# A change to a kernel

A Trainium2 kernel in raw Bass for eight cores. Each change is traced through the code before it is run; then its result is given, and at the end why.

## The inputs

From the reference program:

~~~python
D_MODEL = 1024
BATCH = 1
SEQ = 512
DEPTH = 1
HEAD_DIM = 64
SC_WIDTH = D_MODEL
SC_HEADS = SC_WIDTH // HEAD_DIM
SC_WIN = 3
SSM_WIDTH = D_MODEL
SSM_HEADS = SSM_WIDTH // HEAD_DIM
SSM_GROUPS = 2
SSM_STATE = 128
SSM_CONV = 4
SSM_CHUNK = 128
SSM_GN = SSM_GROUPS * SSM_STATE
SSM_CONV_DIM = SSM_WIDTH + 2 * SSM_GN
MIX_WIDTH = SC_WIDTH + SSM_WIDTH
IN_WIDTH = 3 * SC_WIDTH + SSM_WIDTH + SSM_CONV_DIM + SSM_HEADS
IN_SPLITS = [SC_WIDTH, 2 * SC_WIDTH, 3 * SC_WIDTH, 3 * SC_WIDTH + SSM_WIDTH,
             3 * SC_WIDTH + SSM_WIDTH + SSM_CONV_DIM]
PEER_HEADS = 8
PEER_NKEYS = 128
PEER_EXPERTS = PEER_NKEYS * PEER_NKEYS
PEER_TOPK = 16
PEER_DKEY = 256
PEER_HALF = PEER_DKEY // 2
PEER_BLOCK = 128
DEEPNORM_ALPHA = (2.0 * DEPTH) ** 0.25
DEEPNORM_BETA = (8.0 * DEPTH) ** -0.25
LN_EPS = 1e-5
RMS_EPS = 1e-6
kernel_name = "hymba_conv_ssd_peer_deepnorm_adaln"
_drawn_inputs = setup_inputs
def setup_inputs(seed: int = 0) -> dict:
    key = jax.random.key(seed)
    ks = jax.random.split(key, 24)
    f32 = jnp.float32
    nrm = lambda k, shp, s: jax.random.normal(k, shp, f32) * s
    dt0 = jnp.exp(jax.random.uniform(ks[9], (DEPTH, SSM_HEADS), f32, math.log(1e-3), math.log(1e-1)))
    return {
        "x": nrm(ks[0], (BATCH, SEQ, D_MODEL), 1.0),
        "c": nrm(ks[1], (BATCH, D_MODEL), 1.0),
        "w_cond": nrm(ks[2], (DEPTH, D_MODEL, 6 * D_MODEL), 0.2 * D_MODEL ** -0.5),
        "b_cond": nrm(ks[3], (DEPTH, 6 * D_MODEL), 0.02),
        "w_in": nrm(ks[4], (DEPTH, D_MODEL, IN_WIDTH), D_MODEL ** -0.5),
        "sc_conv_w": nrm(ks[5], (DEPTH, SC_WIN, SC_WIDTH), SC_WIN ** -0.5),
        "ssm_conv_w": nrm(ks[6], (DEPTH, SSM_CONV, SSM_CONV_DIM), SSM_CONV ** -0.5),
        "ssm_conv_b": nrm(ks[7], (DEPTH, SSM_CONV_DIM), 0.02),
        "dt_bias": dt0 + jnp.log(-jnp.expm1(-dt0)),
        "a_log": jnp.log(jax.random.uniform(ks[10], (DEPTH, SSM_HEADS), f32, 1.0, 16.0)),
        "d_skip": 1.0 + nrm(ks[11], (DEPTH, SSM_HEADS), 0.02),
        "sc_norm_w": 1.0 + nrm(ks[12], (DEPTH, SC_WIDTH), 0.02),
        "ssm_norm_w": 1.0 + nrm(ks[13], (DEPTH, SSM_WIDTH), 0.02),
        "w_out": nrm(ks[14], (DEPTH, MIX_WIDTH, D_MODEL), DEEPNORM_BETA * MIX_WIDTH ** -0.5),
        "ln1_g": 1.0 + nrm(ks[15], (DEPTH, D_MODEL), 0.02),
        "ln1_b": nrm(ks[16], (DEPTH, D_MODEL), 0.02),
        "w_query": nrm(ks[17], (DEPTH, D_MODEL, PEER_HEADS * PEER_DKEY), D_MODEL ** -0.5),
        "sub_keys1": nrm(ks[18], (DEPTH, PEER_HEADS, PEER_NKEYS, PEER_HALF), PEER_HALF ** -0.5),
        "sub_keys2": nrm(ks[19], (DEPTH, PEER_HEADS, PEER_NKEYS, PEER_HALF), PEER_HALF ** -0.5),
        "expert_u": nrm(ks[20], (DEPTH, PEER_EXPERTS, D_MODEL), D_MODEL ** -0.5),
        "expert_v": nrm(ks[21], (DEPTH, PEER_EXPERTS, D_MODEL), DEEPNORM_BETA),
        "ln2_g": 1.0 + nrm(ks[22], (DEPTH, D_MODEL), 0.02),
        "ln2_b": nrm(ks[23], (DEPTH, D_MODEL), 0.02),
    }
def setup_inputs(seed=0):
    import zlib
    import numpy as np
    out = dict(_drawn_inputs(seed))
    spreads = {}
    factors = {'d_skip': 2.868, 'ln2_g': 2.82, 'ln2_b': 2.909}
    for name, (base, spread) in spreads.items():
        noise = np.random.default_rng([zlib.crc32(name.encode()), seed]).standard_normal(out[name].shape)
        drawn = base * np.exp(spread * noise) if base else spread * noise
        out[name] = __import__('jax').numpy.asarray(drawn.astype(out[name].dtype))
    for name, factor in factors.items():
        out[name] = (out[name] * factor).astype(out[name].dtype)
    return out
~~~

## The kernel

This version passes the check below. Parts that the changes do not touch are left out, as marked.

~~~python
import math
from contextlib import ExitStack
import concourse.bass as bass
from concourse import mybir
F32 = mybir.dt.float32
F32R = mybir.dt.float32r
U32 = mybir.dt.uint32
ALU = mybir.AluOpType
ACT = mybir.ActivationFunctionType
AX_X = mybir.AxisListType.X
P = 128
CORES = 8
T, D = 512, 1024
TOK = T // CORES
WIN = T
OWN0 = WIN - TOK
KD = D // P
HD, SH, NG = 64, 16, 2
HPG = SH // NG
GW = HPG * HD
K_SC, K_SSM = 3, 4
SCR = TOK + K_SC - 1
KB = D // P
NXB = KB + NG
NXC = NXB + NG
C_COLS = TOK + K_SSM
PRIOR = 4
TT = PRIOR + 1
HEADS, TOPK, NKEYS = 8, 16, 128
HH = HEADS // 2
EXPERTS = NKEYS * NKEYS
LN_EPS, RMS_EPS = 1e-5, 1e-6
ALPHA = 2.0 ** 0.25
FLOOR = -3.0e38
RING = 10
EARLY = 4
C_RING = 4
CONSTS = 24
FIRST_PARAMS = 2
PARAMS = 9
SLOTS = 6
TILES = HH * TOPK
HALVED = 6
SC0 = NXC
Z0 = SC0 + 24
OUT0 = Z0 + 8
Q0 = OUT0 + 16
PIECES = Q0 + 4
UNITS = PIECES // 2 + 6
FIRST, SECOND, GATE1, SHIFT2, SCALE2, GATE2 = range(6)
AHEAD = 2 * KD
HELD_FROM = RING - AHEAD // 2
ORDER = (0, 1, 2, 3, 4, 5, 6, 10, 7, 11, 8, 9)
ROW_TILES = (2, 4, 34, 36)
XA_AFTER, KEYS_AFTER = 16, 29
def slot_of(n):
    return (n - EARLY) % RING
def use_of(n):
    return (n - EARLY) // RING + 1
def layer(nc, a, out):
    with ExitStack() as ctx:
        def sb(name, shape, dt=F32):
            return ctx.enter_context(nc.sbuf_tensor(name, shape, dt))
        def sem(name):
            return ctx.enter_context(nc.semaphore(name))
        banks = ctx.enter_context(nc.psum_tensor("banks", [P, 8, 512], F32))
        bank = [banks[:, i, :] for i in range(8)]
        raw = sb("weights", [P, RING, 2 * D])
        csum = sb("cond_sums", [P, 3, D])
        g1, g2 = sb("gate1_rows", [P, GW]), sb("gate2_rows", [P, GW])
        ident, ones, grp = sb("identity", [P, P]), sb("ones", [P, P]), sb("head_mean", [P, P])
        after, upto = sb("later_tokens", [P, P]), sb("tokens_up_to", [P, TOK])
        both, apart = sb("mean_of_halves", [P, P]), sb("half_difference", [P, P])
# ... lines 74 to 88 left out
        cum, ecum = sb("cums", [P, HPG]), sb("exp_cums", [P, HPG])
# ... lines 90 to 99 left out
        def region(*turns):
            def size(turn):
                return sum(4 * math.prod(shape[1:]) for _, shape, _ in turn)
            longest = max(range(len(turns)), key=lambda i: size(turns[i]))
            held = {}
            for i, turn in enumerate(turns):
                if i != longest:
                    with ExitStack() as passing:
                        held[i] = [passing.enter_context(nc.sbuf_tensor(*t)) for t in turn]
            held[longest] = [sb(*t) for t in turns[longest]]
            return [held[i] for i in range(len(turns))]
        (xT, early), \
            (xde, y, xtok, xdt, state, csb, prod, bsb, conv, ysq, ysc, rs, ymix, btm, cbm), \
            (uv,) = region(
                [("xT", [P, KD, WIN], F32), ("early_weights", [P, EARLY, 2 * D], F32)],
                [("x_weighted", [P, 2, D], F32), ("y", [P, GW], F32), ("x_tokens", [P, GW], F32),
                 ("x_dt", [P, GW], F32), ("state", [P, D], F32),
# ... lines 117 to 121 left out
        (xbT, cT), (keys, u2T, scores, qsb, qT, st, rest, val, idx, idf, tv, pos, pof, picks, gsum) = region(
            [("xb_channels", [P, NXB, WIN], F32), ("c_channels", [P, NG, TOK], F32)],
            [("keys", [P, 2 * HEADS, NKEYS], F32), ("u2_T", [P, KD, TOK], F32),
# ... lines 125 to 128 left out
             ("pair_index_f", [P, 2, TOPK], F32), ("picks", [P, 2, TOPK], F32), ("gate_sum", [P, 2], F32)])
        (craw,), (lnr, lnsrc) = region([("cond_raw", [P, C_RING, D], F32)],
                                       [("ln_rows", [P, 4, GW], F32), ("ln_row_halves", [NG, 4, GW], F32)])
        xd = sb("u2_twice", [P, D])
        (acc,), (xa,) = region([("conv_sums", [P, 2, WIN], F32)], [("residual", [P, GW], F32)])
        uo = sb("u1_own", [P, KD, SCR])
        (decay,), (dtr_rows,) = region([("decay", [P, HPG, TOK], F32)], [("dt_rows", [P, WIN], F32)])
        zs = xde[:, 0, 0:GW]
        dtr = dtr_rows[:, :]
        w_loaded = [sem(f"w_loaded{i}") for i in range(RING)]
        e_loaded = [sem(f"early_loaded{i}") for i in range(EARLY)]
        h_loaded = [sem(f"held_cond_loaded{i}") for i in range(AHEAD)]
        c_loaded = [sem(f"cond_loaded{i}") for i in range(C_RING)]
        x_loaded = [sem(f"xT_loaded{i}") for i in range(2)]
        gathered = [sem(f"gathered{i}") for i in range(SLOTS)]
        s = {n: sem(n) for n in (
            "c_in", "first_in", "par_in", "hrows_in", "b_gates_in", "row_mm", "row_out", "xa_in", "keys_in", "rows_in",
            "stored", "consts", "cact", "cond_used", "cond_mm", "cond_out", "tap", "gate_mm", "gate_out",
            "u1", "own", "piece", "queries",
            "conv", "xbc", "dtr_mm", "dtr_out", "dt_mm", "dt_x", "dt_exp", "dt_w", "dt_ln", "adt", "E_mm", "E_exp",
            "wgt", "cumrow_mm", "seg", "decay", "cum", "ecum", "z_out", "xt_mm", "xde", "bt_out", "st_mm", "state",
            "xo_mm", "xo_out", "xdt", "cb_mm", "cbm", "weights", "yoff_mm", "ydiag_mm", "yoff_out", "gated", "ysum",
            "yln", "yrstd", "ynorm", "yT_mm", "yT", "c_out", "prod", "b_out", "pT_mm", "bT_mm", "pT_out", "ysc",
            "ysq", "mean_mm", "mean_ln", "rstd", "sc_done", "xa_scaled",
            "stats", "var", "ln_ln", "ln_rstd", "shift", "normed", "zT_mm", "u2T", "dup_mm", "xd",
            "q_out", "qT_mm", "qT", "sc_mm", "scores", "shifted", "gexp", "eidx", "dot", "gelu", "diag", "tile_mm",
            "sum_mm", "pair_mm", "scaled", "chain")}
        def summed_at(p):
            return HALVED // 2 + p // 2 + 1 if p < HALVED else p + 1
        def cols(c):
            return slice(c * P, min((c + 1) * P, OWN0)) if c < PRIOR else slice(OWN0, WIN)
        def width(c):
            return cols(c).stop - cols(c).start
        def heads(ap):
            return ap.rearrange("p (h d) -> p h d", d=HD)
        def half(h):
            return slice(h * TOK, (h + 1) * TOK)
        def per_head(ap, n):
            return ap.unsqueeze(2).to_broadcast([n, ap.shape[1], HD])
        def unit(n):
            return early[:, n, :] if n < EARLY else raw[:, slot_of(n), :]
        def piece(q):
            return unit(q // 2)[:, (q % 2) * D:(q % 2 + 1) * D]
        def load_unit(eng, n):
            done = e_loaded[n] if n < EARLY else w_loaded[slot_of(n)]
            eng.dma_start(unit(n), a["w_all"][n]).then_inc(done, 16)
        def cond_unit(i):
            if i < AHEAD:
                return raw[:, HELD_FROM + i // 2, (i % 2) * D:(i % 2 + 1) * D]
            return craw[:, (i - AHEAD) % C_RING, :]
        def cond_signal(i):
            if i < AHEAD:
                return h_loaded[i], 16
            return c_loaded[(i - AHEAD) % C_RING], 16 * ((i - AHEAD) // C_RING + 1)
        def load_cond(eng, first, n):
            for i in range(first, first + n):
                if i >= AHEAD + C_RING:
                    eng.wait_ge(s["cond_used"], i - C_RING + 1)
                eng.dma_start(cond_unit(i), a["w_cond"][i]).then_inc(cond_signal(i)[0], 16)
        def unit_wait(eng, n):
            if n < EARLY:
                eng.wait_ge(e_loaded[n], 16)
            else:
                eng.wait_ge(w_loaded[slot_of(n)], 16 * use_of(n))
        with nc.Block() as block:
            @block.sync
            def _(sp):
                sp.dma_start(cact[:, 0, :], a["cT"]).then_inc(s["c_in"], 16)
                def load_x(h):
                    ks = slice(4 * h, 4 * h + 4)
                    sp.dma_start(xT[:, ks, :], a["xT"][:, ks, :]).then_inc(x_loaded[h], 16)
                load_cond(sp, 0, KD)
                load_x(0)
                load_unit(sp, 0)
                load_unit(sp, 1)
                load_cond(sp, KD, KD)
                load_x(1)
                for n in range(2, UNITS):
                    if n >= EARLY + RING:
                        sp.wait_ge(s["piece"], NXC if n - RING in (4, 5) else 2 * (n - RING) + 2)
                    elif n >= EARLY:
                        sp.wait_ge(s["cond_used"], AHEAD + 1 + 3 * (n - EARLY) // 2)
                    load_unit(sp, n)
                    if n == EARLY:
                        for g, which in ((g1, GATE1), (g2, GATE2)):
                            for h in range(2):
                                first = which * D + h * GW
                                sp.dma_start(g[half(h), :], a["b_cond"][0, first:first + GW].partition_broadcast(TOK))\
                                    .then_inc(s["b_gates_in"], 16)
                    if n == XA_AFTER:
                        sp.wait_ge(s["xbc"], NXC)
                        for h in range(2):
                            sp.dma_start(xa[half(h), :], a["x_own"][:, h * GW:(h + 1) * GW]).then_inc(s["xa_in"], 16)
                    if n == KEYS_AFTER:
                        sp.wait_ge(s["yoff_mm"], 1)
                        sp.dma_start(keys[:, :, :], a["keysT"]).then_inc(s["keys_in"], 16)
                sp.wait_ge(s["cond_used"], 6 * KD)
                for r, name in enumerate(("ln1_g", "ln1_b", "ln2_g", "ln2_b")):
                    for h in range(2):
                        sp.dma_start(lnsrc[h:h + 1, r, :], a[name][:, h * GW:(h + 1) * GW]).then_inc(s["rows_in"], 16)
                sp.wait_ge(s["scaled"], 1)
                sp.dma_start(out[:, 0:GW], xa[half(0), :]).then_inc(s["stored"], 16)
                sp.wait_ge(s["stored"], 32)
            @block.gpsimd
            def _(pool):
                links = [0]
                def const(ins):
                    links[0] += 1
                    ins.then_inc(s["consts"], 1)
                    pool.wait_ge(s["consts"], links[0])
                for t, v in ((ident, 0.0), (ones, 1.0), (after, 1.0), (grp, 0.0)):
                    const(pool.memset(t[:, :], v))
                const(pool.memset(upto[:, :], 1.0))
                const(pool.memset(dtb[:, :, :, :], 0.0))
                const(pool.memset(dtr_rows[:, :], 0.0))
                for h in range(2):
                    const(pool.memset(grp[h * HD:(h + 1) * HD, h * HD:(h + 1) * HD], 1.0 / HD))
                const(pool.affine_select(out=ident[:, :], in_=ident[:, :], compare_op=ALU.not_equal, fill=1.0, base=0,
                                         pattern=[[-1, P]], channel_multiplier=1))
                const(pool.affine_select(out=after[:, :], in_=after[:, :], compare_op=ALU.is_gt, fill=0.0, base=0,
                                         pattern=[[-1, P]], channel_multiplier=1))
                for h in range(2):
                    const(pool.affine_select(out=upto[half(h), :], in_=upto[half(h), :], compare_op=ALU.is_ge, fill=0.0,
                                             base=0, pattern=[[1, TOK]], channel_multiplier=-1))
                const(pool.memset(half_of[:, :], 1.0))
                const(pool.affine_select(out=half_of[:, :], in_=half_of[:, :], compare_op=ALU.is_ge, fill=0.0, base=0,
                                         pattern=[[1, P]], channel_multiplier=-TOK))
                const(pool.affine_select(out=half_of[:, :], in_=half_of[:, :], compare_op=ALU.is_ge, fill=0.0,
                                         base=TOK - 1, pattern=[[-1, P]], channel_multiplier=TOK))
                const(pool.tensor_tensor(sel[:, :], ident[:, 0:TOK], ident[:, TOK:P], ALU.add))
                twice = sel[:, :].unsqueeze(1).to_broadcast([P, 2, TOK])
                const(pool.tensor_scalar(both[:, :].rearrange("p (h t) -> p h t", h=2), twice, 0.5, None, ALU.mult))
                for h, sign in enumerate((1.0, -1.0)):
                    const(pool.tensor_scalar(apart[half(h), :], both[half(h), :], sign, None, ALU.mult))
                const(pool.tensor_tensor(sel_dt[:, :], ident[:, 0:SH], ident[:, 32:32 + SH], ALU.add))
                const(pool.tensor_tensor(sel_dt[:, :], sel_dt[:, :], ident[:, 64:64 + SH], ALU.add))
                const(pool.tensor_tensor(sel_dt[:, :], sel_dt[:, :], ident[:, 96:96 + SH], ALU.add))
                const(pool.iota(iota[:, :], [[1, TOPK]], base=0, channel_multiplier=0,
                                allow_small_or_imprecise_dtypes=True))
                assert links[0] == CONSTS
                pool.wait_ge(s["cond_used"], AHEAD)
                load_cond(pool, AHEAD, 6 * KD - AHEAD)
                for i in range(TILES):
                    j, k = i // TOPK, i % TOPK
                    if k % 8 == 0:
                        pool.wait_ge(s["eidx"], 2 * j + k // 8 + 1)
                    if i >= SLOTS:
                        pool.wait_ge(s["tile_mm"], i - SLOTS + 1)
                    pool.indirect_dma_start(uv[:, i % SLOTS, :], None, a["uv"],
                                            bass.IndirectOffsetOnAxis(ap=eidx[:, j, k:k + 1], axis=0))\
                        .then_inc(gathered[i % SLOTS], 16)
            @block.scalar
            def _(act):
                for tile, name in ((bcond[:, :], "b_condT"), (halo[:, :, :], "halo")):
                    act.dma_start(tile, a[name]).then_inc(s["first_in"], 16)
                act.wait_ge(s["c_in"], 16)
                act.activation(cact[:, 1, :], cact[:, 0, :], ACT.Silu).then_inc(s["cact"], 1)
                act.wait_ge(s["cond_used"], KD)
                for tile, name in ((wdt[:, :, :], "w_dt"), (ssw[:, :, :], "ssm_conv_wT"), (ssb[:, :], "ssm_conv_bT"),
                                   (valid[:, :], "valid"), (scw[:, :, :], "sc_conv_wT"), (scn[:, :], "sc_norm_wT"),
# ... lines 289 to 295 left out
                def pieces_done(n):
                    act.wait_ge(s["piece"], n)
                def last_tap(p, m):
                    n = WIN if m < NXB else TOK
                    first = 0 if m < NXB else C_COLS - TOK
                    act.activation(acc[:, p % 2, 0:n], bank[m % HALVED][:, first:first + n], ACT.Copy,
                                   scale=ssw[:, m, K_SSM - 1:K_SSM]).then_inc(s["tap"], 1)
                def silu(p, m):
                    act.wait_ge(s["conv"], p + 1)
                    o = xbT[:, m, :] if m < NXB else cT[:, m - NXB, :]
                    act.activation(o, acc[:, p % 2, 0:WIN if m < NXB else TOK], ACT.Silu, bias=ssb[:, m:m + 1])\
                        .then_inc(s["xbc"], 1)
# ... lines 308 to 327 left out
                def bt_copy(c):
                    act.wait_ge(s["xt_mm"], c + 1)
                    if c:
                        act.wait_ge(s["st_mm"], c)
                    act.activation(btm[0:width(c), :], bank[7][0:width(c), 256:512], ACT.Copy).then_inc(s["bt_out"], 1)
                act.preload_act_table_set("natural_log_exp_and_others")
                act.wait_ge(s["E_mm"], 1)
                act.wait_ge(s["cum"], 1)
                act.activation(expE[:, :, :], bank[7][:, 128:128 + PRIOR * SH]
                               .rearrange("p (c h) -> p c h", h=SH), ACT.Exp).then_inc(s["E_exp"], 1)
                act.activation(ecum[:, :], bank[7][:, 192:192 + HPG], ACT.Exp).then_inc(s["ecum"], 1)
                act.wait_ge(s["seg"], 1)
                act.activation(decay[:, :, :], decay[:, :, :], ACT.Exp).then_inc(s["decay"], 1)
                def sc_rstd(h):
                    act.wait_ge(s["mean_mm"], h + 1)
                    if h:
                        act.wait_ge(s["sc_done"], h)
                    r2 = rs[:, :, :].rearrange("p j t -> p (j t)")
                    act.activation(r2, bank[(6, 2)[h]][:, 0:4 * TOK], ACT.Ln, bias=eps[:, 0:1]).then_inc(s["mean_ln"], 1)
                    act.wait_ge(s["mean_ln"], h + 1)
                    act.activation(r2, r2, ACT.Exp, scale=-0.5).then_inc(s["rstd"], 1)
                def sc_square(h):
                    act.wait_ge(s["ysc"], h + 1)
                    act.activation(ysq[:, :, :], ysc[:, :, :], ACT.Square).then_inc(s["ysq"], 1)
                def c_copy(h):
                    if h:
                        act.wait_ge(s["prod"], h)
                    act.activation(csb[:, :], bank[(2, 6)[h]][0:SCR, :], ACT.Copy).then_inc(s["c_out"], 1)
                def b_copy(h):
                    if h:
                        act.wait_ge(s["bT_mm"], h)
                    act.activation(bsb[:, :], bank[6][:, :], ACT.Copy).then_inc(s["b_out"], 1)
# ... lines 360 to 391 left out
                def ln_rstd(i):
                    act.wait_ge(s["var"], i + 1)
                    act.activation(rstd[:, i:i + 1], var[:, i:i + 1], ACT.Ln, bias=eps[:, 1:2]).then_inc(s["ln_ln"], 1)
                    act.wait_ge(s["ln_ln"], i + 1)
                    act.activation(rstd[:, i:i + 1], rstd[:, i:i + 1], ACT.Exp, scale=-0.5).then_inc(s["ln_rstd"], 1)
# ... lines 397 to 400 left out
                def queries_out(j):
                    if j == 0:
                        act.wait_ge(s["piece"], PIECES)
                    else:
                        act.wait_ge(s["queries"], j)
                        act.wait_ge(s["qT_mm"], j)
                    act.activation(qsb[:, :], bank[1][:, :], ACT.Copy).then_inc(s["q_out"], 1)
                def queries_T_out(j):
                    act.wait_ge(s["qT_mm"], j + 1)
                    if j:
                        act.wait_ge(s["sc_mm"], j)
                    act.activation(qT[:, :, :], bank[7][:, 256:512].rearrange("p (m t) -> p m t", t=TOK), ACT.Copy)\
                        .then_inc(s["qT"], 1)
                def scores_out(j):
                    act.wait_ge(s["sc_mm"], j + 1)
                    act.activation(scores[:, j, :], bank[0][:, 0:2 * NKEYS], ACT.Copy).then_inc(s["scores"], 1)
                def gate_exp(j):
                    act.wait_ge(s["shifted"], j + 1)
                    act.activation(gates[:, j, :], gates[:, j, :], ACT.Exp, accum_out=gsum[:, 0:1]).then_inc(s["gexp"], 1)
# ... lines 420 to 450 left out
            def _(dve):
                links = [0]
                def link(ins):
                    links[0] += 1
                    ins.then_inc(s["chain"], 1)
                    dve.wait_ge(s["chain"], links[0])
                link(dve.memset(eps[:, 0:1], RMS_EPS))
                link(dve.memset(eps[:, 1:2], LN_EPS))
                def cond_units(first, n):
                    for i in range(first, first + n):
# ... lines 461 to 463 left out
                        if k == 0 and g >= 3:
                            dve.wait_ge(*((s["cond_mm"], 1), (s["cond_mm"], 2), (s["gate_mm"], 2))[g - 3])
                        if k == 0:
                            ins = dve.tensor_scalar(o, w, cact[:, 1, 0:1], None, ALU.mult)
                        else:
                            ins = dve.scalar_tensor_tensor(out=o, in0=w, scalar=cact[:, 1, k:k + 1], in1=o,
                                                           op0=ALU.mult, op1=ALU.add)
                        ins.then_inc(s["cond_used"], 1)
                        dve.wait_ge(s["cond_used"], i + 1)
                def half_columns(h):
                    dve.wait_ge(s["cond_mm"], h + 1)
                    dve.wait_ge(s["first_in"], 16 * FIRST_PARAMS)
                    o, summed, b = (t[:, 0:2 * KD].rearrange("p (a k) -> p a k", a=2)[:, :, 4 * h:4 * h + 4]
                                    for t in (cond, bank[7], bcond))
                    dve.tensor_tensor(o, summed, b, ALU.add).then_inc(s["cond_out"], 1)
                    dve.wait_ge(s["cond_out"], h + 1)
                    link(dve.tensor_scalar(o[:, 1, :], o[:, 1, :], 1.0, None, ALU.add))
                def gate_rows(g, n, o):
                    dve.wait_ge(s["b_gates_in"], 64)
                    dve.wait_ge(s["gate_mm"], n)
                    dve.scalar_tensor_tensor(out=g[:, :], in0=o[:, :], scalar=1.0, in1=g[:, :],
                                             op0=ALU.add, op1=ALU.add).then_inc(s["gate_out"], 1)
# ... lines 486 to 508 left out
                def dt_before_exp():
                    dve.wait_ge(s["hrows_in"], 48)
                    dve.wait_ge(s["dt_mm"], 1)
                    b7 = bank[7][:, 48:48 + TT * SH].rearrange("p (c h) -> p c h", h=SH)
                    link(dve.tensor_tensor(dtb[:, 0], b7, hrows[:, 0:1, :].to_broadcast([P, TT, SH]), ALU.add))
                    link(dve.tensor_scalar(dtb[:, 5], dtb[:, 0], -1.0, None, ALU.mult))
                    dve.tensor_tensor(dtb[:, 1], dtb[:, 0], dtb[:, 5], ALU.min).then_inc(s["dt_x"], 2)
                def dt_before_log():
                    dve.wait_ge(s["dt_exp"], 2)
                    dve.tensor_scalar(dtb[:, 3], dtb[:, 2], 1.0, None, ALU.add).then_inc(s["dt_w"], 1)
                    dve.wait_ge(s["dt_w"], 1)
# ... lines 520 to 536 left out
                def segments():
                    dve.wait_ge(s["cumrow_mm"], 1)
                    link(dve.tensor_tensor(decay[:, :, :], bank[0][:, :].rearrange("p (h t) -> p h t", t=TOK),
                                           cum[:, :].unsqueeze(2).to_broadcast([P, HPG, TOK]), ALU.subtract))
                    dve.tensor_scalar(decay[:, :, :], decay[:, :, :], 0.0, None, ALU.min).then_inc(s["seg"], 1)
                units = (0, 1, 0, 1, 0, 2, 1, 2, 1, 2, 2, 0)
# ... lines 543 to 549 left out
                    elif p == 8:
                        dt_before_log()
                        dt_end()
                gate_rows(g1, 2, bank[6])
                dve.wait_ge(s["E_mm"], 1)
                dve.tensor_copy(cum[:, :], bank[7][:, 192:192 + HPG]).then_inc(s["cum"], 1)
                dve.wait_ge(s["cum"], 1)
                segments()
                dve.wait_ge(s["E_exp"], 1)
                dve.tensor_tensor(wgt[:, :, :], dt[:, 0:PRIOR, :], expE[:, :, :], ALU.mult).then_inc(s["wgt"], 1)
                dve.wait_ge(s["wgt"], 1)
                def fold_scale():
                    dve.wait_ge(s["cond_mm"], 3)
                    link(dve.scalar_tensor_tensor(out=cond[:, 32:40], in0=bank[3][:, 32:40], scalar=1.0, in1=bcond[:, 32:40],
                                                  op0=ALU.add, op1=ALU.add))
                    dve.tensor_tensor(fold[:, 0, :], ln1c[:, 0, :], cond[:, 32:40], ALU.mult)
                    link(dve.tensor_tensor(fold[:, 1, :], ln1c[:, 1, :], cond[:, 32:40], ALU.mult))
                def fold_shift():
                    dve.wait_ge(s["cond_mm"], 4)
                    link(dve.tensor_tensor(cond[:, 24:32], bank[7][:, 24:32], bcond[:, 24:32], ALU.add))
                    link(dve.tensor_tensor(fold[:, 1, :], fold[:, 1, :], cond[:, 24:32], ALU.add))
                def x_weighted(c):
                    dve.wait_ge(s["xt_mm"], c + 1)
                    if c == 0:
                        dve.wait_ge(s["own"], 1)
                        dve.wait_ge(s["piece"], SC0)
                    if c >= 2:
                        dve.wait_ge(s["st_mm"], c - 1)
                    n = width(c)
                    for g in range(NG):
                        ins = dve.tensor_tensor(heads(xde[0:n, c % 2, g * GW:(g + 1) * GW]), heads(bank[g][0:n, :]),
                                                per_head(wgt[0:n, c, g * HPG:(g + 1) * HPG], n), ALU.mult)
                    ins.then_inc(s["xde"], 1)
                def product(h):
                    dve.wait_ge(s["piece"], SC0 + 12 * h + 8)
                    dve.wait_ge(s["c_out"], h + 1)
                    if h:
                        dve.wait_ge(s["pT_mm"], h)
                    dve.tensor_tensor(prod[:, :], bank[(3, 2)[h]][0:SCR, :], csb[:, :], ALU.mult).then_inc(s["prod"], 1)
# ... lines 589 to 605 left out
                def short_norm(h):
                    dve.wait_ge(s["rstd"], h + 1)
                    dve.wait_ge(s["ysq"], h + 1)
                    w = scn[:, 4 * h:4 * h + 4].unsqueeze(2).to_broadcast([P, 4, TOK])
                    link(dve.tensor_tensor(ysc[:, :, :], ysc[:, :, :], w, ALU.mult))
                    dve.tensor_tensor(ymix[:, 4 * h:4 * h + 4, :], ysc[:, :, :], rs[:, :, :], ALU.mult)\
                        .then_inc(s["sc_done"], 1)
# ... lines 613 to 633 left out
                cond_units(41, 1)
                dve.wait_ge(s["ecum"], 1)
                dve.wait_ge(s["yoff_mm"], 1)
                dve.tensor_tensor(heads(y[:, :]), heads(bank[4][:, :]), per_head(ecum[:, :], P), ALU.mult)\
# ... lines 638 to 661 left out
                def half_stats(i, rows):
                    link(dve.bn_stats(stats[:, i, :], rows))
                    dve.bn_aggr(mv[:, i, :], stats[:, i, :]).then_inc(s["stats"], 1)
                def variance(i):
                    dve.wait_ge(s["pair_mm"], i + 1)
                    link(dve.tensor_copy(mvd[:, i, :], bank[5][:, 0:3]))
                    dve.scalar_tensor_tensor(out=var[:, i:i + 1], in0=mvd[:, i, 2:3], scalar=mvd[:, i, 2:3],
                                             in1=mvd[:, i, 1:2], op0=ALU.mult, op1=ALU.add).then_inc(s["var"], 1)
                def mean_shift(i):
                    dve.wait_ge(s["ln_rstd"], i + 1)
                    dve.scalar_tensor_tensor(out=shift[:, i:i + 1], in0=mvd[:, i, 0:1], scalar=-1.0,
                                             in1=rstd[:, i:i + 1], op0=ALU.mult, op1=ALU.mult).then_inc(s["shift"], 1)
# ... lines 674 to 682 left out
                def by_step(ap, i):
                    return ap.rearrange("p (h j) t -> p h j t", h=2)[:, :, 2 * i:2 * i + 2, :]
# ... lines 685 to 692 left out
                def by_set(ap):
                    return ap.rearrange("p (w n) -> p w n", n=NKEYS)
                def best_keys(j, picks8, source):
                    for w in range(2):
                        ins = dve.max(val[:, w, picks8], source[:, w, :])
                    link(ins)
                    for w in range(2):
                        ins = dve.max_index(idx[:, w, picks8], val[:, w, picks8], source[:, w, :])
                    link(ins)
                    link(dve.tensor_copy(idf[:, :, picks8], idx[:, :, picks8]))
                def pair_sums(n):
                    square = [P, n, n]
                    link(dve.tensor_tensor(st[:, 0:n * n].rearrange("p (k b) -> p k b", b=n),
                                           val[:, 0, 0:n].unsqueeze(2).to_broadcast(square),
                                           val[:, 1, 0:n].unsqueeze(1).to_broadcast(square), ALU.add))
# ... lines 708 to 729 left out
                def search_first(j):
                    dve.wait_ge(s["scores"], j + 1)
                    best_keys(j, FIRST8, by_set(scores[:, j, :]))
                    pair_sums(8)
                    best_pairs(j, FIRST8, st[:, 0:64], 8)
                def search_keys(j):
                    for w in range(2):
                        ins = dve.match_replace(by_set(rest[:, :])[:, w, :], val[:, w, FIRST8], by_set(scores[:, j, :])[:, w, :],
                                                FLOOR)
                    link(ins)
                    best_keys(j, LAST8, by_set(rest[:, :]))
                    pair_sums(TOPK)
                def search_last(j):
                    link(dve.match_replace(st[:, :], tv[:, FIRST8], st[:, :], FLOOR))
                    best_pairs(j, LAST8, st[:, :], TOPK)
                    dve.tensor_tensor(gates[:, j, :], tv[:, :], tv[:, 0:1].to_broadcast([P, TOPK]), ALU.subtract)\
                        .then_inc(s["shifted"], 1)
                def gate_end(j):
                    dve.wait_ge(s["gexp"], j + 1)
                    link(dve.reciprocal(gsum[:, 1:2], gsum[:, 0:1]))
                    link(dve.tensor_scalar(gates[:, j, :], gates[:, j, :], gsum[:, 1:2], None, ALU.mult))
# ... lines 751 to 754 left out
                def act_of_token(i):
                    if i % TOPK == 0:
                        gate_end(i // TOPK)
                    dve.wait_ge(s["gelu"], i + 1)
                    if i >= 2:
                        dve.wait_ge(s["tile_mm"], i - 1)
                    dve.tensor_scalar(diag[:, i % 2, :], sel[:, :], acol[:, i:i + 1],
                                      gates[:, i // TOPK, i % TOPK:i % TOPK + 1], ALU.mult, ALU.mult)\
                        .then_inc(s["diag"], 1)
# ... lines 764 to 786 left out
                link(dve.tensor_tensor(xa[:, :], g2[:, :], xa[:, :], ALU.add))
                half_stats(1, xa[:, :])
                dve.wait_ge(s["row_out"], 4)
                variance(1)
                link(dve.scalar_tensor_tensor(out=g2[:, :], in0=xa[:, :], scalar=mvd[:, 1, 0:1], in1=lnr[:, 2, :],
                                              op0=ALU.subtract, op1=ALU.mult))
                dve.wait_ge(s["ln_rstd"], 2)
                dve.scalar_tensor_tensor(out=xa[:, :], in0=g2[:, :], scalar=rstd[:, 1:2], in1=lnr[:, 3, :],
                                         op0=ALU.mult, op1=ALU.add).then_inc(s["scaled"], 1)
            @block.tensor
            def _(pe):
                pe.wait_ge(s["consts"], CONSTS)
                def cond_columns(g, o=7):
                    pe.wait_ge(s["cond_used"], KD * (g + 1))
                    for i in range(KD):
                        c = (i // 4) * KD + 4 * g + i % 4 if g < GATE1 else KD * g + i
                        ins = pe.matmul(bank[o][:, c:c + 1], csum[:, g % 3, i * P:(i + 1) * P], ones[:, 0:1],
                                        start=True, stop=True)
                    ins.then_inc(s["cond_mm"], 1)
                def gate_halves(g, o):
                    pe.wait_ge(s["cond_used"], KD * (g + 1))
                    for h in range(2):
                        pe.matmul(o[half(h), :], ones[:, 0:TOK], csum[:, g % 3, h * GW:(h + 1) * GW],
                                  start=True, stop=True).then_inc(s["gate_mm"], 1)
                def half_tiles(q, tiles=(0, 1)):
                    unit_wait(pe, q // 2)
# ... lines 813 to 822 left out
                def xbc_tile(m):
                    unit_wait(pe, m // 2)
                    pe.wait_ge(s["conv"], m - HALVED + 1)
                    ts = slice(0, WIN) if m < NXB else slice(WIN - C_COLS, WIN)
                    for k in range(KD):
                        ins = pe.matmul(bank[m % HALVED][:, 0:ts.stop - ts.start], piece(m)[:, k * P:(k + 1) * P],
                                        xT[:, k, ts], start=(k == 0), stop=(k == KD - 1))
                    ins.then_inc(s["piece"], 1)
                def token_pieces(q0, o, rows):
                    for i in range(4):
                        unit_wait(pe, (q0 + i) // 2)
                        for kk in range(2):
                            k = 2 * i + kk
                            ins = pe.matmul(o[0:rows, :], uo[:, k, SCR - rows:], piece(q0 + i)[:, kk * 512:(kk + 1) * 512],
                                            start=(k == 0), stop=(k == KD - 1))
                        ins.then_inc(s["piece"], 1)
                def paired_unit(n, o, left, k0):
                    unit_wait(pe, n)
                    for kk in range(4):
                        ins = pe.matmul(o[half(kk % 2), :], left[:, k0 + kk, :], unit(n)[:, kk * 512:(kk + 1) * 512],
                                        start=(k0 + kk < 2), stop=(k0 + kk >= KD - 2))
                    return ins
                def gate_units(i, done):
                    for h in range(2):
                        unit_wait(pe, Z0 // 2 + 2 * h + i)
                    for kk in range(4):
                        k = 4 * i + kk
                        for h in range(2):
                            ins = pe.matmul(bank[6][half(h), :], uo[:, k, SCR - TOK:],
                                            unit(Z0 // 2 + 2 * h + i)[:, kk * 512:(kk + 1) * 512],
                                            start=(k == 0), stop=(k == KD - 1))
                    ins.then_inc(s["piece"], done)
                def paired_pieces(q0, o):
                    for i in range(2):
                        paired_unit(q0 // 2 + i, o, uo[:, :, SCR - TOK:], 4 * i).then_inc(s["piece"], 2)
                def dt_rows():
                    pe.wait_ge(s["par_in"], 16 * PARAMS)
                    for k in range(KD):
                        first = 32 * (k % 4)
                        ins = pe.matmul(bank[6][first:first + SH, :], wdt[:, k, :], xT[:, k, :], start=(k < 4), stop=(k >= 4))
                    ins.then_inc(s["dtr_mm"], 1)
                def dt_tokens():
                    pe.wait_ge(s["dtr_out"], 1)
                    for c in range(PRIOR):
                        pe.matmul(bank[7][:, 48 + c * SH:48 + (c + 1) * SH], dtr[:, c * P:(c + 1) * P], sel_dt[:, :],
                                  start=True, stop=True)
                    for h in range(2):
                        ins = pe.matmul(bank[7][half(h), 48 + PRIOR * SH:48 + TT * SH], dtr[:, OWN0:], sel_dt[:, :],
                                        start=True, stop=True)
                    ins.then_inc(s["dt_mm"], 1)
# ... lines 873 to 889 left out
                def decay_rows():
                    pe.wait_ge(s["conv"], ORDER.index(6) + 1)
                    for r in range(HPG):
                        for g in range(NG):
                            h = g * HPG + r
                            ins = pe.matmul(bank[0][half(g), r * TOK:(r + 1) * TOK],
                                            adt[0:TOK, PRIOR, h:h + 1].to_broadcast([TOK, TOK]), upto[0:TOK, :],
                                            start=True, stop=True)
                    ins.then_inc(s["cumrow_mm"], 1)
# ... lines 899 to 917 left out
                def x_tokens(c):
                    pe.wait_ge(s["xbc"], NXC)
                    if c:
                        pe.wait_ge(s["xde"], c)
                        pe.wait_ge(s["bt_out"], c)
                    else:
                        pe.wait_ge(s["seg"], 1)
                        pe.wait_ge(s["cum"], 1)
                        pe.wait_ge(s["E_exp"], 1)
                        pe.wait_ge(s["ecum"], 1)
                    n = width(c)
                    for j in range(KB):
                        pe.transpose(bank[j // 4][0:n, (j % 4) * P:(j % 4 + 1) * P], xbT[:, j, cols(c)], ident[:, :])
                    for g in range(NG):
                        ins = pe.transpose(bank[7][0:n, 256 + g * P:256 + (g + 1) * P], xbT[:, KB + g, cols(c)], ident[:, :])
                    ins.then_inc(s["xt_mm"], 1)
                def state_sum(c):
                    if c == 0:
                        pe.wait_ge(s["conv"], NXC)
                    pe.wait_ge(s["xde"], c + 1)
                    pe.wait_ge(s["bt_out"], c + 1)
                    n = width(c)
                    for g in range(NG):
                        ins = pe.matmul(bank[4 + g][:, :], btm[0:n, g * P:(g + 1) * P], xde[0:n, c % 2, g * GW:(g + 1) * GW],
                                        start=(c == 0), stop=(c == PRIOR - 1))
                    ins.then_inc(s["st_mm"], 1)
                def own_tokens():
                    pe.wait_ge(s["xde"], PRIOR)
                    for j in range(4):
                        for g in range(NG):
                            ins = pe.matmul(bank[0][half(g), j * P:(j + 1) * P], xbT[:, 4 * g + j, OWN0:], ident[:, :],
                                            start=True, stop=True)
                    ins.then_inc(s["xo_mm"], 1)
                    pe.wait_ge(s["bt_out"], PRIOR)
                    pe.wait_ge(s["xbc"], NXC)
                    for g in range(NG):
                        ins = pe.matmul(bank[7][half(g), 256:256 + TOK], xbT[:, KB + g, OWN0:], cT[:, g, :],
                                        start=True, stop=True)
                    ins.then_inc(s["cb_mm"], 1)
                def product_T(h):
                    pe.wait_ge(s["prod"], h + 1)
                    for j in range(4):
                        ins = pe.transpose(bank[2][:, j * SCR:(j + 1) * SCR], prod[:, j * P:(j + 1) * P],
                                           ident[0:SCR, 0:SCR])
                    ins.then_inc(s["pT_mm"], 1)
                def b_T(h):
                    pe.wait_ge(s["b_out"], h + 1)
                    for j in range(4):
                        ins = pe.matmul(bank[3][:, j * TOK:(j + 1) * TOK], bsb[:, j * P:(j + 1) * P], sel[:, :],
                                        start=True, stop=True)
                    ins.then_inc(s["bT_mm"], 1)
                def head_means(h):
                    pe.wait_ge(s["b_out"], h + 1)
                    pe.wait_ge(s["ysq"], h + 1)
                    pe.matmul(bank[(6, 2)[h]][:, 0:4 * TOK], grp[:, :], ysq[:, :, :].rearrange("p j t -> p (j t)"),
                              start=True, stop=True).then_inc(s["mean_mm"], 1)
                pe.wait_ge(s["own"], 1)
                pe.wait_ge(s["conv"], ORDER.index(8) + 1)
                token_pieces(SC0, bank[2], SCR)
                decay_rows()
                pe.wait_ge(s["conv"], ORDER.index(9) + 1)
                token_pieces(SC0 + 4, bank[3], SCR)
                x_tokens(0)
                pe.wait_ge(s["gate_out"], 1)
                paired_pieces(SC0 + 8, bank[6])
                state_sum(0)
                x_tokens(1)
                product_T(0)
                b_T(0)
                token_pieces(SC0 + 12, bank[6], SCR)
                state_sum(1)
                x_tokens(2)
                pe.wait_ge(s["c_out"], 2)
                head_means(0)
                pe.wait_ge(s["pT_out"], 1)
# ... lines 993 to 1001 left out
                for g in range(NG):
                    ins = pe.matmul(bank[4][half(g), :], cT[:, g, :], state[:, g * GW:(g + 1) * GW], start=True, stop=True)
                ins.then_inc(s["yoff_mm"], 1)
                pe.wait_ge(s["ysc"], 1)
# ... lines 1006 to 1009 left out
                for r in range(HPG):
                    for g in range(NG):
                        ins = pe.matmul(bank[0][half(g), r * HD:(r + 1) * HD], decay[half(g), r, :],
                                        xdt[half(g), r * HD:(r + 1) * HD], start=True, stop=True)
                ins.then_inc(s["ydiag_mm"], 1)
                pe.wait_ge(s["b_out"], 2)
# ... lines 1016 to 1018 left out
                def out_unit(n):
                    unit_wait(pe, OUT0 // 2 + n)
                    pe.wait_ge(*((s["sc_done"], 1), (s["sc_done"], 2), (s["yT"], 1), (s["yT"], 2))[n // 2])
                    for p in range(2):
                        for h in range(2):
                            ins = pe.matmul(bank[4][half(h), :], ymix[:, 2 * n + p, :],
                                            unit(OUT0 // 2 + n)[:, p * D + h * GW:p * D + (h + 1) * GW],
                                            start=(n + p == 0), stop=(n == KD - 1 and p == 1))
                    ins.then_inc(s["piece"], 2)
                pe.wait_ge(s["yoff_out"], 1)
                for n in range(KD):
                    out_unit(n)
                    if n == 2:
                        pe.wait_ge(s["ynorm"], 1)
                        for j in range(4):
                            ins = pe.transpose(bank[0][:, j * P:(j + 1) * P], y[:, j * P:(j + 1) * P], ident[:, :])
                        ins.then_inc(s["yT_mm"], 1)
                def halves_together(i):
                    pe.wait_ge(s["stats"], i + 1)
                    pe.matmul(bank[5][:, 0:2], both[:, :], mv[:, i, :], start=True, stop=True)
                    pe.matmul(bank[5][:, 2:3], apart[:, :], mv[:, i, 0:1], start=True, stop=True).then_inc(s["pair_mm"], 1)
                cond_columns(SCALE2, 3)
                halves_together(0)
                cond_columns(SHIFT2)
                pe.wait_ge(s["normed"], 1)
                for j in range(4):
                    ins = pe.transpose(bank[6 * (j // 2)][:, j % 2 * P:(j % 2 + 1) * P], xa[:, j * P:(j + 1) * P], ident[:, :])
                    if j % 2:
                        ins.then_inc(s["zT_mm"], 1)
                def queries(j):
                    if j:
                        pe.wait_ge(s["q_out"], j)
                    for i in range(2):
                        unit_wait(pe, Q0 // 2 + 2 * j + i)
                    for i in range(2):
                        if not j:
                            pe.wait_ge(s["u2T"], i + 1)
                        for u in range(2):
                            for p in range(2):
                                kk = 2 * i + p
                                ins = pe.matmul(bank[1][half(p), :], u2T[:, 4 * u + kk, :],
                                                unit(Q0 // 2 + 2 * j + u)[:, kk * 512:(kk + 1) * 512],
                                                start=(i + u == 0), stop=(i + u == 2))
                    ins.then_inc(*((s["queries"], 1) if j else (s["piece"], 4)))
                def transposed_queries(j):
                    pe.wait_ge(s["q_out"], j + 1)
                    if j:
                        pe.wait_ge(s["qT"], j)
                    for m in range(4):
                        o, q = bank[7][:, 256 + m * TOK:256 + (m + 1) * TOK], qsb[:, m * P:(m + 1) * P]
                        ins = pe.matmul(o, q, sel[:, :], start=True, stop=True)
                    ins.then_inc(s["qT_mm"], 1)
                def key_scores(j):
                    pe.wait_ge(s["keys_in"], 16)
                    pe.wait_ge(s["qT"], j + 1)
                    if j:
                        pe.wait_ge(s["scores"], j)
                    for h in range(2):
                        for w in range(2):
                            ins = pe.matmul(bank[0][half(h), w * NKEYS:(w + 1) * NKEYS],
                                            qT[:, 2 * h + w, :], keys[:, 2 * (j + HH * h) + w, :],
                                            start=True, stop=True)
                    ins.then_inc(s["sc_mm"], 1)
# ... lines 1082 to 1120 left out
    def columns(v):
        return v.reshape(-1, P).T
    def chunks(w, k):
        return w.reshape(-1, k, P, w.shape[1] // 512, 512).transpose(3, 0, 2, 1, 4).reshape(-1, P, k * 512)
# ... lines 1125 to 1152 left out
    for core in range(CORES):
# ... lines 1154 to 1161 left out
def kernel(**inputs):
# ... lines 1163 to 1167 left out
    a = {n: nc.dram_tensor("in_" + n, v.shape, F32, kind="ExternalInput").ap() for n, v in {**shared, **own[0]}.items()}
    out = nc.dram_tensor("out", (TOK, D), F32, kind="ExternalOutput").ap()
# ... lines 1170 to 1174 left out
~~~

## The check

Each version is built for the chip and then run in the instruction-level simulator with its race detector on. The run must end, and the outputs must be finite and agree with the reference within bounds. A version can fail by a data race, a semaphore race, a deadlock, NaN or inf, wrong values, a read of memory that it has not written, or a refusal by the build. The simulator fills memory that was never written with NaN and refuses most reads of bytes that still belong to an earlier tile.

## Change 1, to the kernel above

~~~diff
--- before.py
+++ after.py
@@ -32,9 +32,9 @@
 LN_EPS, RMS_EPS = 1e-5, 1e-6
 ALPHA = 2.0 ** 0.25
 FLOOR = -3.0e38
-RING = 10
+RING = 8
 EARLY = 4
-C_RING = 4
+C_RING = 8
 CONSTS = 24
 FIRST_PARAMS = 2
 PARAMS = 9
@@ -49,7 +49,6 @@
 UNITS = PIECES // 2 + 6
 FIRST, SECOND, GATE1, SHIFT2, SCALE2, GATE2 = range(6)
 AHEAD = 2 * KD
-HELD_FROM = RING - AHEAD // 2
 ORDER = (0, 1, 2, 3, 4, 5, 6, 10, 7, 11, 8, 9)
 ROW_TILES = (2, 4, 34, 36)
 XA_AFTER, KEYS_AFTER = 16, 29
@@ -139,6 +138,7 @@
         e_loaded = [sem(f"early_loaded{i}") for i in range(EARLY)]
         h_loaded = [sem(f"held_cond_loaded{i}") for i in range(AHEAD)]
         c_loaded = [sem(f"cond_loaded{i}") for i in range(C_RING)]
+        cp_loaded = [sem(f"cond_loaded_by_pool{i}") for i in range(C_RING)]
         x_loaded = [sem(f"xT_loaded{i}") for i in range(2)]
         gathered = [sem(f"gathered{i}") for i in range(SLOTS)]
         s = {n: sem(n) for n in (
@@ -174,12 +174,14 @@
             eng.dma_start(unit(n), a["w_all"][n]).then_inc(done, 16)
         def cond_unit(i):
             if i < AHEAD:
-                return raw[:, HELD_FROM + i // 2, (i % 2) * D:(i % 2 + 1) * D]
+                return raw[:, i // 2, (i % 2) * D:(i % 2 + 1) * D]
             return craw[:, (i - AHEAD) % C_RING, :]
         def cond_signal(i):
             if i < AHEAD:
                 return h_loaded[i], 16
-            return c_loaded[(i - AHEAD) % C_RING], 16 * ((i - AHEAD) // C_RING + 1)
+            if i < AHEAD + C_RING:
+                return c_loaded[i - AHEAD], 16
+            return cp_loaded[(i - AHEAD) % C_RING], 16 * ((i - AHEAD) // C_RING)
         def load_cond(eng, first, n):
             for i in range(first, first + n):
                 if i >= AHEAD + C_RING:
@@ -207,8 +209,10 @@
                     if n >= EARLY + RING:
                         sp.wait_ge(s["piece"], NXC if n - RING in (4, 5) else 2 * (n - RING) + 2)
                     elif n >= EARLY:
-                        sp.wait_ge(s["cond_used"], AHEAD + 1 + 3 * (n - EARLY) // 2)
+                        sp.wait_ge(s["cond_used"], 2 * slot_of(n) + 2)
                     load_unit(sp, n)
+                    if n == 2:
+                        load_cond(sp, AHEAD, C_RING)
                     if n == EARLY:
                         for g, which in ((g1, GATE1), (g2, GATE2)):
                             for h in range(2):
@@ -266,8 +270,7 @@
                 const(pool.iota(iota[:, :], [[1, TOPK]], base=0, channel_multiplier=0,
                                 allow_small_or_imprecise_dtypes=True))
                 assert links[0] == CONSTS
-                pool.wait_ge(s["cond_used"], AHEAD)
-                load_cond(pool, AHEAD, 6 * KD - AHEAD)
+                load_cond(pool, AHEAD + C_RING, 6 * KD - AHEAD - C_RING)
                 for i in range(TILES):
                     j, k = i // TOPK, i % TOPK
                     if k % 8 == 0:
@@ -559,13 +562,13 @@
                 dve.tensor_tensor(wgt[:, :, :], dt[:, 0:PRIOR, :], expE[:, :, :], ALU.mult).then_inc(s["wgt"], 1)
                 dve.wait_ge(s["wgt"], 1)
                 def fold_scale():
-                    dve.wait_ge(s["cond_mm"], 3)
+                    dve.wait_ge(s["cond_mm"], 4)
                     link(dve.scalar_tensor_tensor(out=cond[:, 32:40], in0=bank[3][:, 32:40], scalar=1.0, in1=bcond[:, 32:40],
                                                   op0=ALU.add, op1=ALU.add))
                     dve.tensor_tensor(fold[:, 0, :], ln1c[:, 0, :], cond[:, 32:40], ALU.mult)
                     link(dve.tensor_tensor(fold[:, 1, :], ln1c[:, 1, :], cond[:, 32:40], ALU.mult))
                 def fold_shift():
-                    dve.wait_ge(s["cond_mm"], 4)
+                    dve.wait_ge(s["cond_mm"], 3)
                     link(dve.tensor_tensor(cond[:, 24:32], bank[7][:, 24:32], bcond[:, 24:32], ALU.add))
                     link(dve.tensor_tensor(fold[:, 1, :], fold[:, 1, :], cond[:, 24:32], ALU.add))
                 def x_weighted(c):
@@ -796,6 +799,9 @@
             @block.tensor
             def _(pe):
                 pe.wait_ge(s["consts"], CONSTS)
+                def spare_products(n):
+                    for _ in range(n):
+                        pe.matmul(bank[2][:, :], ones[:, :], csum[:, SHIFT2 % 3, 0:512], start=True, stop=True)
                 def cond_columns(g, o=7):
                     pe.wait_ge(s["cond_used"], KD * (g + 1))
                     for i in range(KD):
@@ -977,6 +983,10 @@
                 decay_rows()
                 pe.wait_ge(s["conv"], ORDER.index(9) + 1)
                 token_pieces(SC0 + 4, bank[3], SCR)
+                pe.wait_ge(s["cum"], 1)
+                pe.wait_ge(s["E_exp"], 1)
+                pe.wait_ge(s["ecum"], 1)
+                cond_columns(SHIFT2)
                 x_tokens(0)
                 pe.wait_ge(s["gate_out"], 1)
                 paired_pieces(SC0 + 8, bank[6])
@@ -1037,14 +1047,16 @@
                     pe.wait_ge(s["stats"], i + 1)
                     pe.matmul(bank[5][:, 0:2], both[:, :], mv[:, i, :], start=True, stop=True)
                     pe.matmul(bank[5][:, 2:3], apart[:, :], mv[:, i, 0:1], start=True, stop=True).then_inc(s["pair_mm"], 1)
+                spare_products(1)
                 cond_columns(SCALE2, 3)
                 halves_together(0)
-                cond_columns(SHIFT2)
+                spare_products(2)
                 pe.wait_ge(s["normed"], 1)
                 for j in range(4):
                     ins = pe.transpose(bank[6 * (j // 2)][:, j % 2 * P:(j % 2 + 1) * P], xa[:, j * P:(j + 1) * P], ident[:, :])
                     if j % 2:
                         ins.then_inc(s["zT_mm"], 1)
+                spare_products(1)
                 def queries(j):
                     if j:
                         pe.wait_ge(s["q_out"], j)
~~~

### Trace

1. The hunks, in order.
- `RING` 10→8 and `C_RING` 4→8: slots of `raw` and `craw`, `slot_of`, `use_of`, the `w_loaded` and `c_loaded` lists.
- `HELD_FROM` is dropped; `cond_unit(i)` for i<16 now uses raw slot i//2.
- New semaphores `cp_loaded`; `cond_signal` gives 16..23 to `c_loaded` and 24..47 to `cp_loaded`.
- SP: units 4..11 wait `cond_used` 2*slot+2; cond 16..23 are issued after unit 2.
- Pool: its `cond_used` wait is gone, and it loads 24..47.
- DVE: `fold_scale` waits `cond_mm` 4, `fold_shift` waits 3.
- PE: `cond_columns(SHIFT2)` moves before `x_tokens(0)`, behind waits on `cum`, `E_exp` and `ecum`; `spare_products` (bank 2, csum slot 0) is called three times.

2. Space and semaphores. `raw` shrinks from 80 KiB to 64 KiB per partition. The `craw` region was max(16, 8+8) = 16 KiB and is now 32 KiB. The net change is 0 bytes. `region` allocates the longest turn last, and `craw` is now strictly the longest. Semaphores: 8+4+16+8+8+2+6 = 52 in lists plus 102 named = 154, under the 256 on the core, of which some are reserved.

3. Held cond units. Does a weight load overwrite a cond tile that is still wanted? Slot s holds cond 2s and 2s+1. Unit 4 (slot 0) waits `cond_used` 2; unit 7 (slot 3) waits 8; unit 11 (slot 7) waits 16. DVE increments once per unit and waits i+1 before going on, so the count means that both tiles are read. Unit 12 falls in the `n >= EARLY + RING` branch.

4. Ring reuse, units 12..37.
- Unit 12 replaces unit 4 and waits NXC=12. Unit 13 replaces 5 and waits 12. The permuted ORDER matters only for these two, since unit 3 is early.
- Unit 14 replaces 6 and waits 14; the token pieces run in order from 12. Unit 17 replaces 9 and waits 20.
- Unit 20 replaces 12 (26) and unit 21 replaces 13 (28). `gate_units` needs 18+20 and then 19+21. The count reaches 28 at the end of `token_pieces(SC0 + 12, ...)`.
- Unit 29 replaces 21 and waits 44. Unit 37 replaces 29 and waits 60, which out unit 7 gives (44+16).
- Query units 30..37 are never replaced, so the separate `queries` counter does not matter.
- `use_of`: unit 4→1, 12→2, 36→5. One load per slot is outstanding, since each reload follows consumption, so a `w_loaded` value has one meaning.

5. Can SP's extra waits close a cycle? After unit 16 (which waits 18 pieces) SP waits `xbc` 12. PE needs only units up to 9 for 20 pieces, and all xbc tiles use units 0..5. After unit 29 SP waits `yoff_mm`; everything printed before that needs at most unit 21. No cycle appears. The exact `gate_units` calls are left out, but the waits are keyed on the replaced unit as before.

6. craw. Cond 16..23 fill slots 0..7 without a wait, and nothing used those bytes before. Pool i=24 waits `cond_used` 17, so cond 16 is read; i=32 waits 25; i=47 waits 40. Signals: i=23 gives c_loaded[7] 16; i=24 gives cp_loaded[0] 16; i=32 gives 32; i=40 and 47 give 48. SP and Pool never increment one semaphore. Each reload follows the read of the previous tile, which itself waited. The lines of `cond_units` that wait on the signal are left out. The later turn `lnsrc` is loaded only after `cond_used` 48.

7. `cond_mm` numbering. PE now issues FIRST 1, SECOND 2, SHIFT2 3, SCALE2 4. `fold_shift` waiting 3 and `fold_scale` waiting 4 match. The csum guards stay right: group 3 waits `cond_mm` 1, group 4 waits 2, group 5 waits `gate_mm` 2.

8. Bank 7 at the moved SHIFT2. It writes columns 24:32. Readers just before are ACT on 128:192 (`E_exp`) and 192:200 (`ecum`), and DVE on 192:200 (`cum`). All three are waited for. DVE's dt read of 48:128 feeds the work before `E_mm`. `segments` reads bank 0 and the SBUF `cum`. So no other engine is shown in bank 7.
Do the columns survive until `fold_shift`? Each `start=True` clears only written-bits, and by the Trainium skill's PSUM page the data outside the output stays. Printed later writers use 256:512. Some PE lines are left out and may touch bank 7; nothing printed overwrites 24:32.

9. The collision on reading. If `fold_shift` ran at `cond_mm` 3 while PE transposed into bank 7, that would be a bank conflict. Its call is in a left-out line. The old order on PE was SCALE2 then SHIFT2, with waits 3 and 4, which suggests `fold_scale` is called first. Then the wait on 4 already puts the read after all `out_unit` work. The next printed bank 7 writer, `transposed_queries`, needs `q_out`, behind `u2T`.

10. Can PE reach SHIFT2's `cond_used` 32? PE waits there before `x_tokens(0)`. DVE's `x_weighted(0)` waits `xt_mm` 1, which `x_tokens(0)` gives. So DVE must consume cond 24..31 before `x_weighted(0)`. The `units` tuple sums to 12; if the conv loop starts at 16, it ends at 28, four short. These four, or a later start, would have to sit in left-out lines before `x_weighted(0)`. The printed code ends at `wgt`, then definitions; the calls up to `cond_units(41, 1)` are not printed. Loading does not obstruct: Pool's cond 31 waits only `cond_used` 24. The cycle is possible but not shown. DVE has a natural gap there while PE does eight token pieces, so units placed in it are plausible.

11. `spare_products`. Operands: `ones` [128,128] and csum slot 0 with 512 fp32 columns, output one full bank: legal. csum slot 0 was completed at `cond_used` 32, which PE has waited for, and no group after 3 uses slot 0. Bank 2's last printed reader is ACT in `sc_rstd(1)`. Out units 2 and 3 waited `sc_done` 2, behind `rstd` 2 and so behind that Ln. `product(1)` read bank 2 before `product_T(1)` could run. No reader uses the spare result, and PE's matmuls land in issue order, so a later bank 2 group overwrites it with its own start. The third call precedes `queries(0)`, which uses bank 1.

12. Weighing. Ring indices, semaphore values, space and banks close on printed lines. The riskiest new access is SHIFT2's write into bank 7, closed by `pe.wait_ge(s["E_exp"], 1)` with its two neighbours. The remaining risk is a deadlock between PE at `cond_used` 32 and DVE at `xt_mm` 1, which depends on left-out calls. The forecast is a pass, with deadlock as the main alternative.

Verdict before the run: it passes the check (chance of passing: 64 in 100).

### Result

The version passed the check. It also gave the right result on a Trainium2 chip.

## Why change 1 passed

A near version failed with a data race:

~~~text
PsumBankConflict: PSUM bank conflict (core 0): PE WRITE(banks) and the earlier DVE READ(banks) both use PSUM bank 7, partitions 0-31, and nothing orders them: the earlier instruction is DVE instruction #112 and engine PE is only synchronized with DVE instructions through #110.
Prior Instruction I-1129 : DVE TensorCopy wait:S[E_mm]>=1 out=[dt.float32@cums_set:[[8, 128], [1, 8]]] in=[dt.float32@banks_set+3776:[[4096, 128], [1, 8]]]  update:S[cum]++1
[cut]
~~~

From that version to this one:

~~~diff
--- before.py
+++ after.py
@@ -984,4 +984,7 @@
                 pe.wait_ge(s["conv"], ORDER.index(9) + 1)
                 token_pieces(SC0 + 4, bank[3], SCR)
+                pe.wait_ge(s["cum"], 1)
+                pe.wait_ge(s["E_exp"], 1)
+                pe.wait_ge(s["ecum"], 1)
                 cond_columns(SHIFT2)
                 x_tokens(0)
~~~

`cond_columns(SHIFT2)` now writes bank 7, columns 24:32, ahead of `x_tokens(0)`. Shortly before that, three instructions read the same bank: DVE's `dve.tensor_copy(cum[:, :], bank[7][:, 192:192 + HPG])`, and ACT's two Exp activations, which signal `E_exp` and `ecum`. In the old order the first PE write to bank 7 after those reads was `x_tokens(0)`, protected by its own waits on `cum`, `E_exp` and `ecum`. The moved block comes in front of those waits, so the version repeats them before it.

The near version lacks exactly those three lines. Its message names the DVE TensorCopy that updates `cum`. Its input offset 3776 is 7 * 512 + 192, which is this read. The PE write is not printed in full, but it is one of the SHIFT2 columns: the added waits removed the conflict, so the write comes after them, and the next bank 7 writes, in `x_tokens(0)`, already stand behind that block's own wait on `cum`. PE was ordered only through DVE #110, and the read is #112. `pe.wait_ge(s["cum"], 1)` closes that pair. The other two waits close the ACT reads, for which no conflict message was printed.

The deciding rule is in the message and on the skill's PSUM page: two engines may not use one bank and quadrant unordered, even at disjoint columns. The page records wrong reads and error 1004 for such collisions on trn2; the near version on a chip is not run.

The trace in hindsight. The forecast was right. Step 8 decided it: it named all three reads of bank 7 and the waits that order them before columns 24:32 are written. 

Step 10 rested on left-out DVE calls: that conditioning units 24 to 31 are consumed before `x_weighted(0)`. The pass settles that PE's wait for `cond_used` 32 and DVE's wait for `xt_mm` 1 form no cycle. Step 9 inferred the order of `fold_scale` and `fold_shift` from the old waits; the pass shows no conflict there but does not print the order. Steps 6, 8 and 11 also leaned on unprinted lines, for the load waits and for other users of banks 7 and 2; the run found no fault in them.

To carry over. When a PE block is moved ahead of another that writes the same PSUM bank, check which waits at the head of the other block ordered earlier DVE and ACT reads of that bank, and whether they now stand before the moved write, even where the columns differ.
